# A change to a kernel

A Trainium2 kernel in Tile. Each change is traced through the code before it is run; then its result is given, and at the end why.

## The inputs

From the reference program:

~~~python
D_MODEL = 1024
BATCH = 1
SEQ = 256
DEPTH = 2
CHUNK = 64
EPS = 1e-6
ROPE_BASE = 10000.0
RET_HEADS = 4
RET_DIM = 128
RET_VDIM = 128
ATT_HEADS = 8
ATT_DIM = 64
ATT_LEFT_CHUNKS = 8
REL_CLIP = 128
REL_SIZE = CHUNK - 1 + REL_CLIP + 1
SB_HEADS = 16
SB_DIM = 64
SB_BLOCK = 128
N_EXPERTS = 16
N_GROUPS = 4
TOP_K = 2
D_EXPERT = 512
N_EVEN = (DEPTH + 1) // 2
N_ODD = DEPTH // 2
RET_W = RET_HEADS * RET_DIM
RET_VW = RET_HEADS * RET_VDIM
ATT_W = ATT_HEADS * ATT_DIM
EVEN_IN = 2 * RET_W + 2 * RET_VW + 3 * ATT_W
EVEN_MIX = RET_VW + ATT_W
EVEN_SPLITS = (RET_W, 2 * RET_W, 2 * RET_W + RET_VW, 2 * RET_W + 2 * RET_VW,
               2 * RET_W + 2 * RET_VW + ATT_W, 2 * RET_W + 2 * RET_VW + 2 * ATT_W)
SB_W = SB_HEADS * SB_DIM
ODD_IN = 3 * SB_W
HEAD_DIM = 64
ROPE_DIM = HEAD_DIM // 4
ROPE_THETA = 500000.0
Q_BLOCK = 128
FOX_HEADS = D_MODEL // (2 * HEAD_DIM)
NSA_HEADS = D_MODEL // (2 * HEAD_DIM)
NSA_KV_GROUPS = 2
NSA_HPG = NSA_HEADS // NSA_KV_GROUPS
def setup_inputs(seed=0):
    out = dict(first_inputs(seed))
    for name, value in second_inputs(seed + 1).items():
        if name != "x":
            out[name + "_2"] = value
    return out
def setup_inputs(seed=0):
    import zlib
    import numpy as np
    out = dict(_drawn_inputs(seed))
    spreads = {}
    factors = {'att_q_norm_g': 8.0,
     'att_k_norm_g': 3.837,
     'ev_cmp_pos_k_2': 29.431,
     'ev_cmp_pos_v_2': 4.089,
     'od_lambda_2': 8.0,
     'od_subln_g_2': 64.0,
     'att_rel_bias': 3.241}
    for name, (base, spread) in spreads.items():
        noise = np.random.default_rng([zlib.crc32(name.encode()), seed]).standard_normal(out[name].shape)
        drawn = base * np.exp(spread * noise) if base else spread * noise
        out[name] = __import__('jax').numpy.asarray(drawn.astype(out[name].dtype))
    for name, factor in factors.items():
        out[name] = (out[name] * factor).astype(out[name].dtype)
    return out
~~~

## The kernel

This version passes the check below. Parts that the changes do not touch are left out, as marked.

~~~python
import math
from collections import deque
from contextlib import ExitStack, contextmanager
import numpy as np
import concourse.bass as bass
import concourse.tile as tile
from concourse import mybir
from concourse._compat import with_exitstack
F32 = mybir.dt.float32
F32R = mybir.dt.float32r
BF16 = mybir.dt.bfloat16
I32 = mybir.dt.int32
# ... lines 13 to 17 left out
P = 128
D = 1024
S = 256
# ... lines 21 to 37 left out
_INS = [
    "x", "c", "ada_w", "ada_b", "norm1_g", "norm2_g", "even_w_in", "even_w_out", "att_q_norm_g",
    "att_k_norm_g", "att_rel_bias", "odd_w_in", "odd_w_out", "router_w", "router_b", "exp_w_gate",
    "exp_w_up", "exp_w_down", "mem_2", "positions_2", "sandwich_g_2", "mem_norm_g_2", "ev_w_in_2",
# ... lines 42 to 46 left out
def _pack(parts):
    offs, cols, n = {}, [], 0
    for name, a in parts:
# ... lines 50 to 53 left out
        cols.append(full)
        n += a.shape[1]
    return np.ascontiguousarray(np.concatenate(cols, axis=1)), offs
def shape_constants():
# ... lines 58 to 67 left out
        ("before", np.tile(np.concatenate([np.arange(4)[None, :] > np.arange(4)[:, None],
                                           np.arange(4)[None, :] < np.arange(4)[:, None]], axis=1).reshape(1, 32), (P, 1))),
# ... lines 70 to 72 left out
        ("slots", np.tile(np.arange(1, 257), (P, 1))),
# ... lines 74 to 87 left out
    t = np.arange(S)
# ... lines 89 to 107 left out
class Net:
    def __init__(self, ctx, tc, I, C, ko, fo):
        self.tc, self.nc, self.I, self.C = tc, tc.nc, I, C
# ... lines 111 to 113 left out
        self.gp = en(tc.tile_pool(name="gp", bufs=1))
        self.ring = en(tc.tile_pool(name="ring", bufs=RING))
        self.hl = en(tc.tile_pool(name="hl", bufs=HL))
        self.sp = en(tc.tile_pool(name="sp", bufs=2))
        self.htp = en(tc.tile_pool(name="ht", bufs=1))
        self.turn, self.nload = [self.ring] * RING, 0
        self.ps = en(tc.tile_pool(name="ps", bufs=8, space=PSUM))
# ... lines 121 to 124 left out
        self.stream, self.split_units, self.raws, self.live, self.hold = deque(), deque(), {}, 0, False
# ... lines 126 to 132 left out
    def phase(self, name, ring=0, shared=False):
# ... lines 134 to 151 left out
        t = self.ps.tile([P, 512], dt, tag="bk", name=name)
# ... lines 153 to 163 left out
        ps = self.bank([P, 4, P], name="warm")
# ... lines 165 to 177 left out
    def load(self, src):
        if len(src.shape) == 4:
            raw = self.slot([P, src.shape[2], src.shape[3]])
# ... lines 181 to 183 left out
        return self.fetch(self.slot([P, src.shape[0] // P, src.shape[1]]), src)
    def slot(self, shape):
        pool = self.turn[self.nload % len(self.turn)]
        self.nload += 1
        return pool.tile(shape, F32, tag="hTlo" if pool is self.htp else "w", name="w")
# ... lines 189 to 202 left out
    def plan_rows(self, W, ks=None):
        nk, n = W.shape[0] // P, W.shape[1]
        kr, ku = self.cut_rows(nk, n)
        for k in ks or range(0, nk, ku):
            k1 = k // kr * kr
            self.stream.append((W, (W.tensor.name, W.offset, k1), W[P * k1:P * (k1 + kr), :], (slice(None), slice(k - k1, k - k1 + ku))))
    def plan_cols(self, W):
        for b in range(W.shape[1] // P):
            c0 = 256 * (b // 2)
            self.stream.append((W, (W.tensor.name, W.offset, c0), W[:, c0:c0 + 256],
                                (slice(None), slice(None), slice(128 * (b % 2), 128 * (b % 2) + 128))))
    def plan_out(self, W, order=None, halves=()):
        nk = W.shape[0] // P
        kr = min(nk, 4)
        for k1 in (order or range(0, nk, 2))[::kr // 2]:
            for c in range(2):
                for k0 in range(0, kr, 2):
# ... lines 220 to 222 left out
                    self.stream.append((W, (W.tensor.name, W.offset, k1, c), src,
                                        (slice(None), slice(k0, k0 + 2))))
    def plan_ffn(self, l):
        def raw(w, f):
# ... lines 227 to 231 left out
            self.stream.append((W, (w, l, c0), src, sl))
        for w in ("ffn_wg_2", "ffn_wu_2"):
            for k in (0, 4):
                W = self.I[w][l]
                self.stream.append((W, (w, l, 0), W[:, 0:256], (slice(None), slice(k, k + 4))))
# ... lines 237 to 242 left out
    def plan(self, on):
        I = self.I
# ... lines 245 to 251 left out
        if on("moe0"):
            self.stream.append(None)
# ... lines 254 to 260 left out
        if on("moe1"):
            self.stream.append(None)
# ... lines 263 to 287 left out
    def split_ahead(self, n):
        if self.hold:
            n = 1 if n > AHEAD else self.pre
        while len(self.split_units) < n and self.stream and self.stream[0] is not None \
# ... lines 292 to 295 left out
            self.split_units.append((W, self.wsplit(self.raws[key][sl])))
# ... lines 297 to 333 left out
    def later(self, n, f):
        self.late.append([n, f])
# ... lines 336 to 348 left out
    def along(self, work, rate=1.0):
        self.light.append([work, 0.0, rate])
# ... lines 351 to 380 left out
    def lin_rows(self, hT, W, evac):
# ... lines 382 to 385 left out
        for t in range(2):
            ps = self.bank([P, n], name="lin")
            for k0 in range(0, nk, ku):
                if t == 0:
                    units.append(self.unit(W))
# ... lines 391 to 427 left out
    def hT_tiles(self):
        return (self.htp.tile([P, KD, S], F32R, tag="hThi", name="hThi"),
                self.htp.tile([P, KD, S], F32R, tag="hTlo", name="hTlo"))
# ... lines 431 to 435 left out
        ps = self.bank([P, 4, P], name="tr")
# ... lines 437 to 439 left out
    def norm_cols(self, ps, hT, t, k0, A=None, B=None, both=False):
# ... lines 441 to 511 left out
    def spread(self, ap, rs, scale=1.0):
        ps = self.bank([P, S], name="rsb")
# ... lines 514 to 516 left out
        R = ap.tile([P, S], F32, name="rsb")
        self.nc.scalar.activation(R, ps, AF.Copy, scale=scale)
# ... lines 519 to 529 left out
        ps = self.bank([P, n, P], name="trr")
# ... lines 531 to 542 left out
        nc, I = self.nc, self.I
# ... lines 544 to 567 left out
    def biases(self):
        I = self.I
        v = self.sp.tile([P, P], F32, tag="e2", name="v1")
# ... lines 571 to 575 left out
        ps = self.bank([P, P], name="vt")
        self.tr(ps, v)
        self.nc.vector.tensor_copy(c, ps)
    def vectors(self, ap):
        nc, I = self.nc, self.I
# ... lines 581 to 606 left out
        mk = self.sp.tile([P, 4 * P], F32, tag="e2", name="mk")
# ... lines 608 to 614 left out
    def ada_start(self):
        self.modc, self.moda, self.gate = [], [], {}
        for l in range(2):
            self.modc.append(self.gp.tile([P, 6, 8], F32, name=f"modc{l}"))
            self.moda.append(self.gp.tile([P, 2, 8], F32, name=f"moda{l}"))
# ... lines 620 to 623 left out
    def ada_load(self, n):
        for l, w, half in list(self.ada_todo)[:n]:
            self.ada_raw.extend(self.ada_part(l, w, half, r) for r in range(2))
# ... lines 627 to 630 left out
        nc, I = self.nc, self.I
# ... lines 632 to 684 left out
    def out_start(self, oT, W, ks, parts, order=None):
# ... lines 686 to 728 left out
    def add_gated(self, gate):
        nc = self.nc
        def done(t, ps):
            for c in range(2):
                tmp = self.sp.tile([P, 512], F32, tag="gt" if t else "e2", name="gt2")
# ... lines 734 to 738 left out
    def post_norm(self, ps, t, gbc, rs=None, out=None):
# ... lines 740 to 746 left out
        for c in range(2):
            tmp.append(self.sp.tile([P, 512], F32, tag="e2", name="gt2"))
# ... lines 749 to 767 left out
    def add_mask(self, ps, mask, stop=True):
# ... lines 769 to 772 left out
        ps = [self.bank([P, 384], name="sc") for _ in qk]
# ... lines 774 to 777 left out
    def att_rows(self, ap, ps, more=None, mask=None, scale=1.0, tag=""):
# ... lines 779 to 793 left out
    def p_T(self, ap, p, bufs=2):
        ps = self.bank([P, 384], name="pT")
# ... lines 796 to 806 left out
    def weights_rows(self, ap, ps, more=None, mask=None, gate=None):
# ... lines 808 to 815 left out
    def both(self, o, pT, vs, first=True, last=True):
        for j, (oc, pc) in enumerate(((slice(0, 256), slice(0, 256)), (slice(128, 256), slice(256, 384)))):
            for b in range(2):
                self.nc.tensor.matmul(o[64 * b:64 * b + 64, oc], vs[b][:, j, :], pT[b][:, pc], start=first and j == 0,
                                      stop=last and j == 1, tile_position=(0, 64 * b))
# ... lines 821 to 824 left out
        nc, I = self.nc, self.I
# ... lines 826 to 842 left out
    def mixer0(self):
        nc, I = self.nc, self.I
        W = I["even_w_in"][0]
        fo = self.fo
        with self.phase("m0") as ap:
            oT = ap.tile([P, KD, S], F32R, name="oTh"), ap.tile([P, KD, S], F32R, name="oTl")
# ... lines 849 to 885 left out
            def rotated(dst):
                def evac(t, ps):
                    v = ps.rearrange("p (h two d) -> p h two d", h=4, two=2)
                    t1 = self.sp.tile([P, 4, 2, 64], F32, tag="e1", name="e1")
                    t2 = self.sp.tile([P, 4, 2, 64], F32, tag="e2", name="e2")
# ... lines 891 to 904 left out
            def normed(i, g, scale):
                def evac(t, ps):
# ... lines 907 to 913 left out
                    qn = self.sp.tile([P, 8, 64], F32, tag="e2", name="e2")
                    nc.vector.tensor_tensor(qn, ps.rearrange("p (h d) -> p h d", h=8),
                                            r.unsqueeze(2).to_broadcast([P, 8, 64]), op=ALU.mult)
                    if not att:
                        att["qk"] = self.sp.tile([P, 2, 4, S], F32, tag="xn", name="aqk", bufs=1)
# ... lines 919 to 964 left out
            self.todo.extend([gates, lin(hT, cols(4), normed(0, self.c2[:, 121:122], 0.125)), keys])
# ... lines 966 to 980 left out
            for t in range(2):
# ... lines 982 to 986 left out
                g = self.sp.tile([P, 4, 128], F32, tag="e2", name="e2")
# ... lines 988 to 999 left out
            self.todo.extend([values, self.out_start(oT, I["even_w_out"][0], 6, [(0, 0), (0, 1), (1, 0)])])
# ... lines 1001 to 1017 left out
            def out(j):
                self.need(values)
                o = self.bank([P, S], name="ao")
# ... lines 1021 to 1045 left out
    def moe(self, l):
        nc, I, tc = self.nc, self.I, self.tc
# ... lines 1048 to 1050 left out
        with self.phase(f"moe{l}", MOE_RING, True) as mp:
            self.table("sigmoid_and_others")
            self.pending = None
# ... lines 1054 to 1098 left out
            def rank(val, n, nm):
                c = self.sp.tile([P, n, 4, 8], F32, tag="gt", name=nm + "c")
                own = val.unsqueeze(3).to_broadcast([P, n, 4, 4])
                other = val.unsqueeze(2).to_broadcast([P, n, 4, 4])
                V.tensor_tensor(c[:, :, :, 0:4], other, own, op=ALU.is_gt)
                V.tensor_tensor(c[:, :, :, 4:8], other, own, op=ALU.is_ge)
# ... lines 1105 to 1129 left out
            V.scalar_tensor_tensor(rk, pr, 1.0, pick, op0=ALU.add, op1=ALU.mult)
            pc = self.bank([1, 16], name="pc")
            mm(pc, ones[:, 0:1], pick[:, 0, :], start=True, stop=False)
            mm(pc, ones[:, 0:1], pick[:, 1, :], start=False, stop=True)
            self.warm(WARM[3])
            cnt = mp.tile([1, 8], F32, name="cnt")
            V.tensor_reduce(cnt, pc.rearrange("p (a b) -> p a b", b=2), axis=AX.X, op=ALU.max)
            V.tensor_scalar(cnt[:, 0:FIRST], cnt[:, 0:FIRST], 32.0, None, op0=ALU.add)
            V.tensor_reduce(cnt[:, 0:1], cnt, axis=AX.X, op=ALU.max)
            cnti = mp.tile([1, 8], I32, name="cnti")
            V.tensor_copy(cnti, cnt)
            cs = mp.tile([P, 2, 16], F32, name="cs")
            V.tensor_tensor(cs, sc, pick, op=ALU.mult)
            den = mp.tile([P, 2], F32, name="den")
            V.tensor_reduce(den, cs, axis=AX.X, op=ALU.add)
            V.reciprocal(den, den)
            V.tensor_tensor(cs, cs, den.unsqueeze(2).to_broadcast([P, 2, 16]), op=ALU.mult)
            ch = mp.tile([P, 2, 16], F32R, name="ch")
            cl = mp.tile([P, 2, 16], F32R, name="cl")
            self.split(cs, ch, cl)
            def hot(ps, c0, n):
                m, ohs = 2 * len(ps), []
                io = slots[:, c0:c0 + n].unsqueeze(1).to_broadcast([P, m, n])
                for t in range(2):
                    if m == 4:
                        oh = kept[:, t, :].rearrange("p (e s) -> p e s", e=m)
                    else:
                        oh = mp.tile([P, m, n], F32R, tag=f"oh{m}{t}", name="oh")
                    e = rk[:, t, 2 * ps[0]:2 * ps[0] + m].unsqueeze(2).to_broadcast([P, m, n])
                    V.tensor_tensor(oh, e, io, op=ALU.is_equal)
                    ohs.append(oh.rearrange("p e s -> p (e s)"))
                return ohs
            def gather(oh, hg, k0=0, k1=KD):
                n = hg.shape[2]
                per = min(512 // n, 4)
                for b0 in range(k0, k1, per):
                    ph = self.bank([P, per, n], name="ph")
                    for b in range(per):
                        for i, (t, xx) in enumerate(((0, xh), (0, xl), (1, xh), (1, xl))):
                            pin(mm(ph[:, b, :], xx[:, t, 128 * (b0 + b):128 * (b0 + b) + 128], oh[t],
                                   start=i == 0, stop=i == 3))
                    for b in range(per):
                        k = b0 + b
                        nc.scalar.activation(hg[:, k, :], ph[:, b, :], AF.Identity,
                                             scale=A[:, k:k + 1], bias=B[:, k:k + 1])
            def places(oh, p, r):
                pS = self.bank([P, 256], name="pS")
                pw = self.bank([P, 16], name="pw")
                for t in range(2):
                    self.tr(pS[:, 128 * t:128 * t + 128], oh[t].bitcast(F32))
                    mm(pw, oh[t], ch[:, t, :], start=t == 0, stop=False)
                    mm(pw, oh[t], cl[:, t, :], start=False, stop=t == 1)
                Sm = kept[:, 3 if r else 2, :]
                if not r:
                    ws = mp.tile([P, 1], F32, tag="ws", name="ws", bufs=3)
                else:
                    ws = mp.tile([P, 1], F32, tag="wsa", name="wsa")
                nc.scalar.copy(Sm, pS)
                m = 32 if r else 64
                for i in range(P // m):
                    e = 2 * p + i % 2
                    nc.scalar.copy(ws[m * i:m * i + m, :], pw[m * i:m * i + m, e:e + 1])
                return Sm, ws
            def prepare(p, k1=KD):
                hg = self.sp.tile([P, KD, 256], F32, tag="xn", name="hg", bufs=1)
                self.first = hot((p, p + 1), 0, 64), hg
                gather(*self.first, 0, k1)
            def up(p, W):
                new = p == 0
                if new:
                    prepare(0, 4)
                oh, hg = self.first
                q = slice(128 * (p % 2), 128 * (p % 2) + 128)
                pg = self.bank([P, 512], name="pg")
                pu = self.bank([P, 512], name="pu")
                for w, pp in ((W[0], pg), (W[1], pu)):
                    for k in range(KD):
                        if new and w is W[0] and k == 4:
                            gather(oh, hg, 4, 8)
                        for j in range(2):
# ... lines 1210 to 1216 stand in the diff
                V.tensor_tensor(hd, hd, pu, op=ALU.mult)
                pt = self.bank([P, 4, P], name="hT")
                for k in range(4):
# ... lines 1220 to 1225 stand in the diff
            def scatter(py, t, c, Sm, eh, el):
                mm(py, Sm, eh, start=True, stop=False)
# ... lines 1228 to 1234 stand in the diff
                    for c in range(2):
                        for k in range(k0, k0 + 2):
                            for j in range(2):
# ... lines 1238 to 1246 stand in the diff
                    cs = slice(512 * c, 512 * c + 512)
                    of = self.sp.tile([P, 512], F32, tag="gt", name="of")
                    V.scalar_tensor_tensor(of, po[c], ws, gate[:, cs], op0=ALU.mult, op1=ALU.mult)
                    if last and c:
                        back(1)
                    nc.scalar.copy(eh[c], of)
                    lo = V.tensor_tensor(el[c], of, eh[c].bitcast(F32), op=ALU.subtract)
                    if last:
                        pin(lo)
                    if last and c == 0:
                        self.table("natural_log_exp_and_others")
                self.pending = back
                if last:
                    back(3)
                    if l:
                        self.split_ahead(PRE)
            def more_up(p, r, W, hidT):
                oh = hot((p,), 32 + 32 * r, 32)
                hg = self.sp.tile([P, KD, 64], F32, tag="e1", name="hga")
                gather(oh, hg)
                pp = self.bank([P, 512], name="pgu")
                for gu in ((0, 1),) if W else ((0,), (1,)):
                    w = W[:2] if W else [weights(src, 512, p, self.spare) if c in gu else None
                                         for c, src in enumerate(("exp_w_gate", "exp_w_up"))]
                    for k in range(KD):
                        for c in gu:
                            for j in range(2):
                                i = 2 * c + j
                                mm(pp[32 * i:32 * i + 32, :], hg[:, k, 32 * j:32 * j + 32], w[c][j][k // 4][:, k % 4, :],
                                   start=k == 0, stop=k == KD - 1, tile_position=(0, 32 * i))
                twice = self.sp.tile([P, 2, 2, 64], F32R, tag="gt", name="ohd")
                for t in range(2):
                    V.tensor_copy(twice[:, t], oh[t].unsqueeze(1).to_broadcast([P, 2, 64]))
                Sm, ws = places([twice[:, t].rearrange("p c s -> p (c s)") for t in range(2)], p, r)
                hd = self.sp.tile([P, 512], F32, tag="gt", name="hda")
                nc.scalar.copy(hd, pp)
                pt = self.bank([P, 4, P], name="hT")
                for k in range(4):
                    self.tr(pt[:, k, :], hd[:, 128 * k:128 * k + 128])
                nc.scalar.activation(hidT, pt[:, :, 0:64], AF.Silu)
                V.tensor_tensor(hidT, hidT, pt[:, :, 64:128], op=ALU.mult)
                return Sm, ws
            def more_down(p, W, hidT, Sm, ws):
                po = self.bank([P, 512], name="po")
                w = W[2] if W else weights("exp_w_down", 256, p, self.spare)
                for k in range(4):
                    for i in range(4):
                        j, c = i % 2, i // 2
                        mm(po[32 * i:32 * i + 32, :], hidT[:, k, 32 * j:32 * j + 32],
                           w[j][k // 2][:, k % 2, 512 * c:512 * c + 512], start=k == 0, stop=k == 3,
                           tile_position=(0, 32 * i))
                of = self.sp.tile([P, 512], F32, tag="gt", name="of")
                for c in range(2):
                    h = slice(64 * c, 64 * c + 64)
                    V.scalar_tensor_tensor(of[h, :], po[h, :], ws[h, :], gate[h, 512 * c:512 * c + 512], op0=ALU.mult,
                                           op1=ALU.mult)
                eh, el = (self.sp.tile([P, 512], F32R, tag="e1", name="eoa") for i in range(2))
                self.split(of, eh, el)
                for c in range(2):
                    h = slice(64 * c, 64 * c + 64)
                    for t in range(2):
                        scatter(self.bank([P, 512], name="py"), t, c, Sm[h, 128 * t:128 * t + 128], eh[h, :], el[h, :])
            def rounds(r):
                with tc.If(left > 32 + 32 * r):
                    for rr, pp in [(1, e) for e in range(FIRST if r == 2 else 0)] + [(r, e) for e in range(8)]:
                        hidT = self.sp.tile([P, 4, 64], F32, tag="e2", name="hidTa")
                        more_down(pp, None, hidT, *more_up(pp, rr, None, hidT))
                    if r < 6:
                        rounds(r + 1)
            engines = (mybir.EngineType.PE, mybir.EngineType.DVE, mybir.EngineType.Activation)
            def weights(src, step, p, into=None):
                w = I[src][l, 2 * p], I[src][l, 2 * p + 1]
                n = w[0].shape[1]
                into = [t.rearrange("p (k n) -> p k n", n=n) for t in into or [self.slot([P, 2048]) for i in range(4)]]
# ... lines 1321 to 1334 stand in the diff
                if p < FIRST:
                    down(W, *up(p, W))
                    continue
                count = nc.values_load(cnti[0:1, p:p + 1], min_val=0, max_val=S, engines=engines)
                hidT = self.sp.tile([P, 4, 64], F32, tag="e2", name="hidTb")
                with tc.If(count > 64):
                    Sm, ws = more_up(p, 1, W, hidT)
# ... lines 1342 to 1348 stand in the diff
        V, Sc = nc.vector, nc.scalar
        mm = nc.tensor.matmul
        with self.phase("m1", 1) as ap:
            oT = ap.tile([P, KD, S], F32R, name="oTh"), ap.tile([P, KD, S], F32R, name="oTl")
            hT = self.norm_T(self.x, *self.scale_shift(1, 0))
            part = {}
            nuinc = ap.tile([P, P], F32R, name="nuinc")
            nones = ap.tile([P, P], F32R, name="nones")
            def dense(g):
                qkv = self.room()[:, 0:1536].rearrange("p (i b s) -> p i b s", i=3, b=2)
                part[g] = qT, kT, v = [qkv[:, i] for i in range(3)]
                yield from self.lin_rows(hT, W[:, 2048 + 256 * g:2304 + 256 * g], lambda t, ps: self.copy(v[:, t, :], ps))
                yield from self.lin_cols(hT, W[:, 256 * g:256 * g + 256],
                                         lambda b, ps: Sc.activation(qT[:, b, :], ps, AF.Copy, scale=0.125))
                yield from self.lin_cols(hT, W[:, 1024 + 256 * g:1280 + 256 * g], lambda b, ps: self.copy(kT[:, b, :], ps))
            st = {}
            us = self.sp.tile([P, 5, 384], F32R, tag="xn", name="us", bufs=1)
            def scores(j):
                if j % 2 == 0:
                    self.drain()
                    if j < 6:
                        self.todo.append(dense(j // 2 + 1))
                    else:
                        self.todo.append(self.out_start(oT, I["odd_w_out"][0], 6, [(0, 0), (0, 1), (1, 0)]))
                qT, kT, _ = part[j // 2]
                m = j % 2
                zz = [self.bank([P, 384], name="z") for _ in range(2)]
                for os, ks, qs in ((slice(0, 256), slice(0, 128), slice(0, 256)),
                                   (slice(256, 384), slice(128, 256), slice(128, 256))):
                    for b, z in zip((0, 64), zz):
                        pin(mm(z[:, os], kT[b:b + 64, m, ks], qT[b:b + 64, m, qs], start=os.start == 0, stop=False))
                st[j] = []
                for b, z in enumerate(zz):
                    self.add_mask(z, "stick")
                    u = self.sp.tile([P, 384], F32, tag="e1", name="u")
                    V.tensor_scalar(u, z, 60.0, None, op0=ALU.min)
                    Sc.activation(u, u, AF.Exp)
                    Sc.activation(u, u, AF.Ln, bias=1.0)
                    V.tensor_tensor(u, u, z, op=ALU.max)
                    uh = ap.tile([P, 384], F32R, tag="uh", name="uh", bufs=4)
                    ul = us[:, (2 * j + b) % 5, :]
                    self.split(u, uh, ul)
                    st[j].append((z, uh, ul))
            def sums(j):
                for b, (z, *uu) in enumerate(st[j]):
                    for u in uu:
                        mm(z[:, 0:256], nuinc, u[:, 0:256], start=False, stop=False, skip_group_check=True)
                        mm(z[:, 128:256], nones, u[:, 256:384], start=False, stop=False, skip_group_check=True)
                        mm(z[:, 256:384], nuinc, u[:, 256:384], start=False, stop=u is uu[1], skip_group_check=True)
                    a = ap.tile([P, 384], F32, tag="a", name="a", bufs=2)
                    Sc.activation(a, z, AF.Exp)
                    st[j][b] = a
            def out(j):
                o, v = self.bank([P, 256], name="so"), part[j // 2][2]
                for os, t, as_ in ((slice(0, 256), 0, slice(0, 256)), (slice(128, 256), 1, slice(256, 384))):
                    for b, a in enumerate(st[j]):
                        vs = slice(128 * (j % 2) + 64 * b, 128 * (j % 2) + 64 * b + 64)
                        mm(o[64 * b:64 * b + 64, os], v[:, t, vs], a[:, as_], start=t == 0, stop=t == 1,
                           tile_position=(0, 64 * b))
                self.finish(oT, o, j)
                self.ready = j + 1
            pin = self.tc.keep_in_program_order
            first = self.sp.tile([P, 2, P], F32, tag="e2", name="sums")
            pin(nc.gpsimd.dma_start(first, self.C["sums"][:, P:].rearrange("p (i q) -> p i q", i=2)))
            self.run(dense(0))
            self.flush()
            self.along(self.ada(8, True), ADA1)
            pin(V.tensor_copy(nones, first[:, 0, :]))
            pin(V.tensor_copy(nuinc, first[:, 1, :]))
            for i in range(10):
                for lag, step in ((0, scores), (2, out), (1, sums)):
                    if 0 <= i - lag < 8:
                        step(i - lag)
                        self.fill(2.2)
            self.drain()
            self.settle()
            self.router(1)
            self.out_end(self.add_gated(self.gate[1, 2]), False)
    def rope_setup(self):
        nc = self.nc
        V = nc.vector
        with self.tc.tile_pool(name="rp", bufs=1) as rp:
# ... lines 1431 to 1445 left out
            for nm, ph in (("cos2", 0.25), ("sin2", 0.0)):
# ... lines 1447 to 1459 left out
                self.trig.append(o)
    def rope_rows(self, view, t, nh):
# ... lines 1462 to 1464 left out
        a = self.sp.tile([P, 4, nh, 8], F32, tag="e2", name="rope")
# ... lines 1466 to 1471 left out
    def mixer2(self):
        nc, I = self.nc, self.I
        V, Sc, G = nc.vector, nc.scalar, nc.gpsimd
        mm = nc.tensor.matmul
        W = I["ev_w_in_2"][0]
        with self.phase("m2") as ap:
# ... lines 1478 to 1486 left out
            nqT = ap.tile([P, 4, S], F32, name="nqT")
            kT2 = ap.tile([P, 2, S], F32, name="kT2")
# ... lines 1489 to 1492 left out
            fall = ap.tile([72, S], F32R, name="fall")
# ... lines 1494 to 1504 left out
            def dense(g):
                c0 = 256 * g
                if not fx:
                    fx["qk"] = self.sp.tile([P, 2, 4, S], F32, tag="xn", name="fqk", bufs=1)
# ... lines 1509 to 1544 left out
            def forget():
# ... lines 1546 to 1555 left out
                pg = self.bank([72, S], name="fall")
# ... lines 1557 to 1562 left out
            def compressed():
# ... lines 1564 to 1594 left out
                for nm in "kv":
# ... lines 1596 to 1601 left out
                    part.append(self.sp.tile([P, P], F32, tag="e2", name="cpart"))
# ... lines 1603 to 1624 left out
                rep = self.sp.tile([P, 2, 4, 16], F32, tag="e2", name="rep")
# ... lines 1626 to 1652 left out
                pt = self.bank([P, S], name="csT")
# ... lines 1654 to 1669 left out
            def nout(i):
                m, br = i // 2, i % 2
                if br == 0:
                    cz["o"] = self.bank([P, S], name="no")
# ... lines 1674 to 1699 left out
            def out(j):
                o = self.bank([P, S], name="fo")
# ... lines 1702 to 1711 left out
            oT = ap.tile([P, KD, S], F32R, name="oTh"), ap.tile([P, KD, S], F32R, name="oTl")
            self.ready = 0
            self.todo.extend([first, second,
# ... lines 1715 to 1720 left out
    def mixer3(self):
        nc, I = self.nc, self.I
        V, Sc, G = nc.vector, nc.scalar, nc.gpsimd
        mm = nc.tensor.matmul
        W = I["od_w_in_2"][0]
        lam_init = 0.8 - 0.6 * math.exp(-0.3 * 1)
        with self.phase("m3") as ap:
# ... lines 1728 to 1744 left out
            def dense(g):
                qT = ap.tile([P, 2, S], F32, tag="qT", name="qT", bufs=2)
                kT = ap.tile([P, 2, S], F32, tag="kT", name="kT", bufs=2)
# ... lines 1748 to 1765 left out
            def scores(h):
                if h % 2 == 0:
                    self.drain()
                    if h < 6:
                        self.todo.append(dense(h // 2 + 1))
                    else:
                        self.todo.append(self.out_start(oT, I["od_w_out_2"][0], 6, [(0, 0), (0, 1), (1, 0)]))
# ... lines 1773 to 1776 left out
                for br in range(2):
# ... lines 1778 to 1781 left out
                    st[h].append((p, sm))
# ... lines 1783 to 1789 left out
            def out(h):
# ... lines 1791 to 1800 left out
                def turn():
                    ps = self.bank([P, S], name="trr")
# ... lines 1803 to 1811 left out
            oT = ap.tile([P, KD, S], F32R, name="oTh"), ap.tile([P, KD, S], F32R, name="oTl")
# ... lines 1813 to 1834 left out
    def cross(self, l):
        nc, I = self.nc, self.I
        V, Sc = nc.vector, nc.scalar
        mm = nc.tensor.matmul
        with self.phase(f"ca{l}") as ap:
            kT, v = self.kv[:, 0], self.kv[:, 1]
            qT = ap.tile([P, 2, S], F32, name="qT")
            keys = self.memory_keys(l)
            hT, fs = self.norm_raw(ap, self.sand(l, 2),
                               (ap.tile([P, KD, S], F32R, name="hTh"), ap.tile([P, KD, S], F32R, name="hTl")),
                                   lambda t, hT: (next(keys), next(keys)))
            self.run(keys)
            oT = ap.tile([P, 2, S], F32R, name="oTh"), ap.tile([P, 2, S], F32R, name="oTl")
# ... lines 1848 to 1857 left out
            self.todo.extend([values, self.out_start(oT, I["ca_wo_2"][l], 0, [])])
# ... lines 1859 to 1900 left out
    def ffn(self, l, out=None):
        nc, I = self.nc, self.I
        V, Sc = nc.vector, nc.scalar
        mm = nc.tensor.matmul
        with self.phase(f"ff{l}", 2) as ap:
# ... lines 1906 to 1908 left out
            def rows(t, hT):
                units.extend(self.unit(W) for W in (wg, wg, wu, wu) if t == 0)
                pairs.append(self.bank([P, 2, 256], name="pr"))
# ... lines 1912 to 1926 left out
            fh = ap.tile([P, 2, S], F32R, name="fh")
            fl = ap.tile([P, 2, S], F32R, name="fl")
# ... lines 1929 to 1940 left out
            def up(f):
# ... lines 1942 to 1948 left out
                if not rsb:
                    rsb.append(self.spread(ap, rs))
# ... lines 1951 to 1957 left out
            def down(f, t, cc=(0, 1)):
                if t == 0:
                    act[f] += self.unit(wd)
                gh, gl, wh, wl = act[f]
                ts = slice(128 * t, 128 * t + 128)
                for c in cc:
                    cs = slice(512 * c, 512 * c + 512)
                    self.mm3(y[t][c], (gh[:, ts], gl[:, ts]), (wh[:, 0, cs], wl[:, 0, cs]), f == 0, f == nf - 1,
                             f >= late)
                if t and 1 in cc:
                    self.free()
            late = nf - 4
            for f in range(2, nf + 1):
# ... lines 1971 to 1976 left out
                if f == nf:
                    down(late, 1)
                for d in ((0, 1) if f == 2 else (f - 1,)):
                    down(d, 0)
                    if d < late:
                        down(d, 1)
            self.post_norm(y[0], 0, gbc, (rs, rsd), out)
            self.hold = True
            for c in range(2):
                for f in range(late + 1, nf):
                    down(f, 1, (c,))
            self.post_norm(y[1], 1, gbc, (rs, rsd), out)
@with_exitstack
def tile_net(ctx, tc, I, C, ko, fo, out, stages=None):
    nc = tc.nc
    net = Net(ctx, tc, I, C, ko, fo)
    on = lambda s: stages is None or s in stages
# ... lines 1994 to 2044 left out
    arrays, I = {}, {}
# ... lines 2046 to 2048 left out
        I[name] = nc.dram_tensor(f"in_{name}", a.shape, mybir.dt.from_np(a.dtype), kind="ExternalInput").ap()
# ... lines 2050 to 2059 left out
~~~

## The check

Each version is built for the chip and then run in the instruction-level simulator with its race detector on. The run must end, and the outputs must be finite and agree with the reference within bounds. A version can fail by a data race, a semaphore race, a deadlock, NaN or inf, wrong values, a read of memory that it has not written, or a refusal by the build. The simulator fills memory that was never written with NaN and refuses most reads of bytes that still belong to an earlier tile. Tile gives a tile its slot at its first write; tiles of one tag take their slots in the order in which the code first writes them, while other ready work may be reordered; a deadlock over slots is found when the kernel is built.

## Change 1, to the kernel above

~~~diff
--- before.py
+++ after.py
@@ -1210,7 +1210,7 @@
                             pin(mm(pp[64 * j:64 * j + 64, :], hg[:, k, q][:, 64 * j:64 * j + 64], w[j][k // 4][:, k % 4, :],
                                    start=k == 0, stop=k == KD - 1, tile_position=(0, 64 * j)))
                 if self.pending:
-                    self.pending()
+                    self.pending(2)
                 Sm, ws = places([oh[t][:, q] for t in range(2)], p, 0)
                 hd = self.sp.tile([P, 512], F32, tag="e1", name="hd")
                 nc.scalar.activation(hd, pg, AF.Silu)
@@ -1220,6 +1220,8 @@
                     self.tr(pt[:, k, :], hd[:, 128 * k:128 * k + 128])
                 hidT = self.sp.tile([P, 4, P], F32, tag="e2", name="hidT")
                 V.tensor_copy(hidT, pt)
+                if self.pending:
+                    self.pending(2)
                 if p in (1, 3, 5):
                     prepare(p + 1)
                 return hidT, Sm, ws
@@ -1228,7 +1230,7 @@
                 mm(py, Sm, el, start=False, stop=True)
                 xs = self.x[:, t, 512 * c:512 * c + 512]
                 V.tensor_tensor(xs, xs, py, op=ALU.add)
-            def down(W, hidT, Sm, ws, last=False):
+            def down(W, hidT, Sm, ws, last=False, between=None):
                 eo = self.htp.tile([P, 4, 512], F32R, tag="hThi", name="eo")
                 po = [self.bank([P, 512], name="po") for c in range(2)]
                 for k0 in (0, 2):
@@ -1238,9 +1240,11 @@
                                 pin(mm(po[c][64 * j:64 * j + 64, :], hidT[:, k, 64 * j:64 * j + 64],
                                        W[2][j][k // 2][:, k % 2, 512 * c:512 * c + 512], start=k == 0, stop=k == 3,
                                        tile_position=(0, 64 * j)))
+                if between:
+                    between()
                 eh, el = [eo[:, c, :] for c in range(2)], [eo[:, 2 + c, :] for c in range(2)]
                 order = [(c, t) for c in range(2) for t in range(2)]
-                def back(n=4):
+                def back(n):
                     for c, t in [order.pop(0) for i in range(n)]:
                         scatter(self.bank([P, 512], name="py"), t, c, Sm[:, 128 * t:128 * t + 128], eh[c], el[c])
                 for c in range(2):
@@ -1321,14 +1325,20 @@
                 cut = [(j, k0) for k0 in range(0, w[0].shape[0], step) for j in range(2)]
                 t = [self.fetch(raw, w[j][k0:k0 + step, :]) for raw, (j, k0) in zip(into, cut)]
                 return t[0::2], t[1::2]
+            def first_two(p):
+                return [weights("exp_w_gate", 512, p), weights("exp_w_up", 512, p)]
+            def rest():
+                nonlocal left
+                W.extend(first_two(7))
+                self.spare = [self.slot([P, 2048]) for i in range(4)]
+                left = nc.values_load(cnti[0:1, 0:1], min_val=0, max_val=2 * S, engines=engines + (mybir.EngineType.SP,))
+                rounds(2)
+            left, W = None, []
             for p in range(8):
-                W = [weights("exp_w_gate", 512, p), weights("exp_w_up", 512, p)]
-                self.spare = [self.slot([P, 2048]) for i in range(4)]
-                if p == 7:
-                    left = nc.values_load(cnti[0:1, 0:1], min_val=0, max_val=2 * S,
-                                          engines=engines + (mybir.EngineType.SP,))
-                    rounds(2)
-                W.append(weights("exp_w_down", 256, p, self.spare))
+                if p < 7:
+                    W = first_two(p)
+                    self.spare = None
+                W = W[-2:] + [weights("exp_w_down", 256, p, self.spare)]
                 if p == 7:
                     self.turn, self.nload = [self.ring] * RING, 0
                     self.resume()
@@ -1342,7 +1352,7 @@
                 own = up(p, W)
                 with tc.If(count > 64):
                     more_down(p, W, hidT, Sm, ws)
-                down(W, *own, p == 7)
+                down(W, *own, p == 7, rest if p == 6 else None)
     def mixer1(self):
         nc, I = self.nc, self.I
         W = I["odd_w_in"][0]
~~~

### Trace

1. The diff, hunk by hunk.
 - `up`, before `places`: `self.pending()` becomes `self.pending(2)`, so two scatters of pair p-1 instead of four.
 - `up`, after `V.tensor_copy(hidT, pt)`: a second `self.pending(2)`. It touches tag "bk" (banks `py`), `self.x`, the old `Sm`, and the old `eo` (tag "hThi").
 - `down` signature: adds `between=None`.
 - `down`, after the `po` matmuls: calls `between()`; `back(n=4)` becomes `back(n)`.
 - The p loop: adds `first_two` and `rest`; `left` and `W` are set before the loop; `self.spare` is None for p < 7; `W = W[-2:] + [...]`. It touches tag "w" slots and the register `left`.
 - The last call: `down(W, *own, p == 7, rest if p == 6 else None)`.

2. Count of scatters. `order` holds four pairs: (0,0), (0,1), (1,0), (1,1), as (c, t). For p = 0, `self.pending` is None after `self.pending = None`, so neither call runs. For p = 1 the first call pops (0,0) and (0,1), and the second pops (1,0) and (1,1). A middle trip, p = 4, does the same on the closure of pair 3. At p = 7 the closure of pair 6 is emptied in the same way; then `down(7)` with `last` runs `back(1)` and `back(3)`, which is four. No pop from an empty list and no printed call of `back` without an argument remains.

3. What does a delayed half of `back` still read? The line is `scatter(self.bank([P, 512], name="py"), t, c, Sm[:, 128 * t:128 * t + 128], eh[c], el[c])`. It reads `eh[1]` and `el[1]`, views of `eo` of pair p-1, and `Sm`, the value returned by `places` for pair p-1.
 - `eo`: the next tile under "hThi" is created in `down(p)` and first written there by `nc.scalar.copy(eh[c], of)`. Both halves of `back` are emitted in `up(p)`, before `down(p)`, so the old `eo` still holds its data.
 - `Sm`: `places` has `Sm = kept[:, 3 if r else 2, :]`. `up` calls it with r = 0, so every pair's `Sm` is the same slice `kept[:, 2, :]`, not a fresh tile from a rotating tag. It is filled by `nc.scalar.copy(Sm, pS)`.

4. The order of writes and reads on `kept[:, 2, :]`, by hand.
 - p = 0: `places` writes the placement of pair 0. `down(0)` stores `back` as pending.
 - p = 1: `self.pending(2)` reads it for (0,0) and (0,1), correctly. Then `Sm, ws = places([oh[t][:, q] ...], p, 0)` overwrites the slice with pair 1's placement. Then comes the `hidT` copy, and `self.pending(2)` reads the slice for (1,0) and (1,1) with `eh[1]`, `el[1]` of pair 0.
 - p = 4: the same, with outputs of pair 3 and the placement of pair 4.
 - p = 7: outputs of pair 6 under the placement of pair 7. Pair 7 itself is right, as all its scatters run in `down(7)` with no later `places`.
 Could a copy keep the older placement? The closure holds only an access pattern on `kept`, and the second index is the constant 2 when r is 0. The allocation of `kept` is left out, but no shape of it makes one fixed index two places. Previously all four scatters were issued ahead of `places`, so the single slice was enough.

5. Is this a race or a wrong value? Both accesses are in one tile, so the overwrite and the later read are ordered by Tile's history of that tile: the matmul waits for the ScalarE copy. The first half's reads come before the copy and are likewise ordered. The slice always has finite, written contents. The read is therefore well ordered and returns the wrong pair's matrix.

6. Size of the effect. `mm(py, Sm, eh, ...)` moves the 128 slot rows of a pair to their token rows. With pair 1's matrix, row s of pair 0's output is added to the token in slot s of pair 1. `V.tensor_tensor(xs, xs, py, op=ALU.add)` then adds it into `self.x[:, t, 512:1024]`. Pairs 0 to 6 of 8 put columns 512 to 1023 on the wrong tokens, in both MoE layers if both run. The bound is not printed, but half of nearly every expert contribution is misplaced, far above rounding.

7. `ws` is per call, tag "ws" with bufs=3, and it is consumed in `down` before `back`. `Sm` was the operand of `back` that `up` refills before the second half.

8. The list `W`. For p < 7, `W = first_two(p)`, and `W[-2:]` plus the down weights gives three items. In `down(6)` the parameter `W` and the variable of `moe` are one list; `rest` does `W.extend(first_two(7))`, giving five. `W[2]` has already been used by the matmuls issued above `between()`, and extending moves no earlier index anyway. At p = 7, `W[-2:]` is gate and up of pair 7. `nonlocal left` finds `left, W = None, []` in `moe`, and `rounds` reads `left` after `rest` sets it. `FIRST` is not printed; `rest` is passed only if p = 6 does not take the `continue`.

9. Slots "w". Each p < 7 takes 4 + 4 + 4 with `into` None, and p = 7 takes 4 + 4, then 4 for `spare`, reused by its down weights. The succession is that of the earlier code. Do the loads for pair 7 wait on something later in program order? The readers of pair 6's slots, among them the `W[2]` matmuls, are all issued before `between()`, so no such wait follows.

10. `rounds(2)` inside `down(6)`. It uses `kept[:, 3, :]`, "wsa", "e1", "e2", "gt", "oh20" and "oh21". Live across it are, among others, the two `po` banks, `Sm` at index 2, `ws`, and `self.first`, whose `hg` is under "xn"; `rounds` writes none of these. Up's `hidT` under "e2" has had its last read in the `po` matmuls. PSUM has eight slots of "bk" and two are held, leaving six for `ph`, `pgu`, `pS`, `pw`, `hT`, `po` and `py`; `ph` ends with its activations and `pw` with `ws`, so six suffice in succession. `eo` is first written after `rounds`, and `rounds` takes nothing from "hThi".

11. New operands: the added `self.pending(2)` issues matmuls into PSUM and VectorE adds with a single PSUM input, `py`. The Trainium skill's PSUM page allows a VectorE instruction at most one tensor input from PSUM, so the form is legal.

12. Weighing. The move of `rounds` and the slot handling close on the printed lines. The split of `pending` does not: its second half reads `kept[:, 2, :]` after `places` has refilled it, on every schedule, and the data stays finite. The forecast is a run that ends with wrong values.

Verdict before the run: it gives wrong values (chance of passing: 3 in 100).

### Result

The version deadlocked.

~~~text
DeadlockException: Deadlock detected!
Tile w_10432 (needed by I-10433, InstDMACopy from kernel.py::190) is waiting for a slot of tag 'w' (without tag= or offset=, a tile's tag is its name) of pool 'ring' (bufs=5); all of that tag's slots are held by w_3707, w_3712, w_3713, w_3714, w_3715.
Tile ph_3744 (needed by I-3737, BassTileConditionalBlock from kernel.py::1314) is waiting for a slot of tag 'bk' of pool 'ps' (bufs=8); only 2 of that tag's slots are held (by po_3686, po_3687), but this control-flow block can't start until as many are free as its body uses.
Tile w_11422 (needed by I-11423, InstDMACopy from kernel.py::190) is waiting for a slot of tag 'w' (without tag= or offset=, a tile's tag is its name) of pool 'm1_ring' (bufs=1); all of that tag's slots are held by w_11192.
If the tiles on a line above must be live at the same time, raise bufs= for their tag or give some of them another tag.
  line 2066, in kernel: with tile.TileContext(nc, schedule_with_timeline_sim=True) as tc:
~~~

## Why change 1 failed

Another version passed the same check. Against the failing version:

~~~diff
--- before.py
+++ after.py
@@ -1211,7 +1211,6 @@
                                    start=k == 0, stop=k == KD - 1, tile_position=(0, 64 * j)))
                 if self.pending:
                     self.pending(2)
-                Sm, ws = places([oh[t][:, q] for t in range(2)], p, 0)
                 hd = self.sp.tile([P, 512], F32, tag="e1", name="hd")
                 nc.scalar.activation(hd, pg, AF.Silu)
                 V.tensor_tensor(hd, hd, pu, op=ALU.mult)
@@ -1222,6 +1221,7 @@
                 V.tensor_copy(hidT, pt)
                 if self.pending:
                     self.pending(2)
+                Sm, ws = places([oh[t][:, q] for t in range(2)], p, 0)
                 if p in (1, 3, 5):
                     prepare(p + 1)
                 return hidT, Sm, ws
@@ -1230,7 +1230,7 @@
                 mm(py, Sm, el, start=False, stop=True)
                 xs = self.x[:, t, 512 * c:512 * c + 512]
                 V.tensor_tensor(xs, xs, py, op=ALU.add)
-            def down(W, hidT, Sm, ws, last=False, between=None):
+            def down(W, hidT, Sm, ws, last=False):
                 eo = self.htp.tile([P, 4, 512], F32R, tag="hThi", name="eo")
                 po = [self.bank([P, 512], name="po") for c in range(2)]
                 for k0 in (0, 2):
@@ -1240,8 +1240,6 @@
                                 pin(mm(po[c][64 * j:64 * j + 64, :], hidT[:, k, 64 * j:64 * j + 64],
                                        W[2][j][k // 2][:, k % 2, 512 * c:512 * c + 512], start=k == 0, stop=k == 3,
                                        tile_position=(0, 64 * j)))
-                if between:
-                    between()
                 eh, el = [eo[:, c, :] for c in range(2)], [eo[:, 2 + c, :] for c in range(2)]
                 order = [(c, t) for c in range(2) for t in range(2)]
                 def back(n):
@@ -1313,7 +1311,6 @@
             def rounds(r):
                 with tc.If(left > 32 + 32 * r):
                     for rr, pp in [(1, e) for e in range(FIRST if r == 2 else 0)] + [(r, e) for e in range(8)]:
-                        hidT = self.sp.tile([P, 4, 64], F32, tag="e2", name="hidTa")
                         more_down(pp, None, hidT, *more_up(pp, rr, None, hidT))
                     if r < 6:
                         rounds(r + 1)
@@ -1329,13 +1326,13 @@
                 return [weights("exp_w_gate", 512, p), weights("exp_w_up", 512, p)]
             def rest():
                 nonlocal left
-                W.extend(first_two(7))
+                W.extend(first_two(6))
                 self.spare = [self.slot([P, 2048]) for i in range(4)]
                 left = nc.values_load(cnti[0:1, 0:1], min_val=0, max_val=2 * S, engines=engines + (mybir.EngineType.SP,))
                 rounds(2)
             left, W = None, []
             for p in range(8):
-                if p < 7:
+                if p != 6:
                     W = first_two(p)
                     self.spare = None
                 W = W[-2:] + [weights("exp_w_down", 256, p, self.spare)]
@@ -1352,7 +1349,9 @@
                 own = up(p, W)
                 with tc.If(count > 64):
                     more_down(p, W, hidT, Sm, ws)
-                down(W, *own, p == 7, rest if p == 6 else None)
+                if p == 5:
+                    rest()
+                down(W, *own, p == 7)
     def mixer1(self):
         nc, I = self.nc, self.I
         W = I["odd_w_in"][0]
~~~

The message names the cycle's core: the conditional block (`with tc.If(left > 32 + 32 * r)`, entered by `rounds(2)`) cannot start because two "bk" slots are held by po_3686 and po_3687, the two `po` banks of `down(6)`. `between()` stands after their matmuls but before their only readers, `V.scalar_tensor_tensor(of, po[c], ...)`. By the message, the block needs as many free banks as its body uses. One `more_up` plus `more_down` takes 11 bank tiles: two `ph`, `pgu`, `pS`, `pw`, `hT`, `po` and four `py`. Six were free, so the block's demand must exceed six.

The readers cannot overtake: `of` takes tag "gt", whose tiles inside the block (`ohd`, `hda`, `of`) are written first in code order. That link is likely; the message does not print it. The waits for ring and m1_ring look like consequences: w_3707 and w_3712 to w_3715 are probably weights of pair 7 that `first_two(7)` loads and only the `more_up` and `up` of p = 7 read, behind the block. They are not `self.spare`, whose slots would be taken only at a first write, inside the block that never starts.

Before the change, `rounds(2)` ran at p == 7 ahead of `up`, with no `po` live. The repair drops `between` and calls `rest()` after `up(5)` and before `down(5)` allocates its banks, with `first_two(6)` and `p != 6` shifted to match. Dropping `hidTa` spares an "e2" slot while up's `hidT` is still live; whether that was required is not run. The cycle is cured, not silenced.

The trace in hindsight. Step 10 went wrong. It counted "leaving six" and closed with "so six suffice in succession". That assumed the block could start while `po` is held outside and recycle the other six banks within itself. A Tile `If` is scheduled as one unit that nothing outside can interleave with, and the message adds that this block can't start until as many "bk" slots are free as its body uses. The printed code showed `po` matmuls before `between()` and the reads after it, and 11 bank tiles per pair in the body. Holding even two of eight banks across the block was the place to stop.

Step 10 also listed "gt" as used by `rounds` without noticing that the later `of`, the bank's reader, queues on that same tag. Step 12 carried the error on: it said that the move of `rounds` and the slot handling "close on the printed lines", and so forecast a run that ends.

Steps 3 to 6 found a second fault, not run because no program was built: `places` refills `kept[:, 2, :]` before the second `self.pending(2)`. The printed order supports it. The passing version does not have it: `places` moved below that call.

To carry over. When a change moves a Tile `If` block between a PSUM bank's matmul and its reader, count the tag's slots held outside against all that the block's body uses. Then check whether the reader shares a pool tag with tiles inside the block, which would keep it behind the block.
